# A change to a kernel

A Trainium2 kernel in raw Bass. Each change is traced through the code before it is run; then its result is given, and at the end why.

## The inputs

From the reference program:

~~~python
D_MODEL = 1024
BATCH = 1
SEQ = 256
DEPTH = 2
N_RET_HEADS = 4
RET_HEAD_DIM = 128
RET_WIDTH = N_RET_HEADS * RET_HEAD_DIM
POOL_WINDOWS = (2, 4, 8, 16)
POOL_GROUP_DIM = 128
POOL_WIDTH = len(POOL_WINDOWS) * POOL_GROUP_DIM
MIX_WIDTH = RET_WIDTH + POOL_WIDTH
IN_WIDTH = 4 * RET_WIDTH + POOL_WIDTH
CHUNK = 128
ROPE_BASE = 10000.0
CONV_WIDTH = 31
D_FF = -(-8 * D_MODEL // (3 * 256)) * 256
EPS = 1e-6
N_EVEN = (DEPTH + 1) // 2
N_ODD = DEPTH // 2
N_MIXERS = 2
CONV_WIDTH_2 = 3
HEAD_DIM = 64
N_Q_HEADS = D_MODEL // HEAD_DIM
N_KV_HEADS = 4
GROUP = N_Q_HEADS // N_KV_HEADS
WINDOW = 128
BLOCK = 128
D_FF_2 = ((8 * D_MODEL // 3 + 255) // 256) * 256
QKV_WIDTH = (N_Q_HEADS + 2 * N_KV_HEADS) * HEAD_DIM
N_CONV_LAYERS = (DEPTH + 1) // 2
N_ATTN_LAYERS = DEPTH // 2
_drawn_inputs = setup_inputs
def setup_inputs(seed=0):
    out = dict(first_inputs(seed))
    for name, value in second_inputs(seed + 1).items():
        if name != "x":
            out[name + "_2"] = value
    return out
def setup_inputs(seed=0):
    import zlib
    import numpy as np
    out = dict(_drawn_inputs(seed))
    spreads = {}
    factors = {'conv_b_pw1': 7.315,
     'conv_b_dw': 3.604,
     'conv_ln_b': 7.818,
     'conv_b_pw2': 4.713,
     'attn_q_gain_2': 5.508,
     'attn_k_gain_2': 7.588,
     'attn_sinks_2': 74.83}
    for name, (base, spread) in spreads.items():
        noise = np.random.default_rng([zlib.crc32(name.encode()), seed]).standard_normal(out[name].shape)
        drawn = base * np.exp(spread * noise) if base else spread * noise
        out[name] = __import__('jax').numpy.asarray(drawn.astype(out[name].dtype))
    for name, factor in factors.items():
        out[name] = (out[name] * factor).astype(out[name].dtype)
    return out
~~~

## The kernel

This version passes the check below. Parts that the changes do not touch are left out, as marked.

~~~python
from contextlib import ExitStack
import numpy as np
import concourse.bass as bass
from concourse import mybir
F32 = mybir.dt.float32
F32R = mybir.dt.float32r
I32 = mybir.dt.int32
ALU = mybir.AluOpType
ACT = mybir.ActivationFunctionType
AX = mybir.AxisListType
P = 128
D = 1024
T = 256
KD = D // P
FF = 2816
KF = FF // P
EPS = 1e-6
PIECE = 1024
CHUNK = 2 * PIECE
RAW = 3
RING = 6
SCR = 12032
TAPS = 12
DIAGS = 24
COLS = {}
# ... lines 26 to 29 left out
    COLS[_name] = _at
    _at += _n
NCOL = _at
C_ID, C_DEC, C_NEG, C_COR, C_INV, C_SGN = 0, 128, 128 + 1024, 1536, 1600, 1601
NCONST = 1602
QG, KG, SK, NROW = 0, 64, 128, 144
# ... lines 36 to 41 left out
HALF_PI = float(np.float32(np.pi / 2))
PI_IN = 3.1415925
class Queue:
    def __init__(self, sem):
        self.sem, self.n, self.items, self.seen = sem, 0, [], {}
    def wait(self, *toks):
        for sem, val in toks:
            if self.seen.get(id(sem), 0) < val:
                self.seen[id(sem)] = val
                self.items.append(lambda e, s=sem, v=val: e.wait_ge(s, v))
    def op(self, fn, *toks):
        self.wait(*toks)
        self.n += 1
        self.items.append(lambda e: fn(e).then_inc(self.sem, 1))
        return (self.sem, self.n)
    def raw(self, fn, *toks):
        self.wait(*toks)
        self.items.append(lambda e: fn(e))
# ... lines 60 to 63 left out
    def __init__(self, aps):
        self.aps, self.free, self.i = aps, [[] for _ in aps], -1
# ... lines 66 to 69 left out
def stretch(ap, axis, n):
    shape = list(ap.shape)
    shape.insert(axis, n)
    return ap.unsqueeze(axis).broadcast_to(shape)
def model_kernel(nc, w, poolw, xT, pos, cols, rows, consts, out):
    ctx = ExitStack()
    with ctx:
        def sb(name, shape, dt=F32):
            return ctx.enter_context(nc.sbuf_tensor(name, shape, dt))
        def sem(name):
            return ctx.enter_context(nc.semaphore(name))
        raw_t = sb("raw_t", [P, RAW, CHUNK])
        hi_t = sb("hi_t", [P, RING, PIECE], F32R)
        lo_t = sb("lo_t", [P, RING, PIECE], F32R)
        h = sb("h", [P, KD, T])
        xh = sb("xh", [P, KD, T], F32R)
        xl = sb("xl", [P, KD, T], F32R)
        fh = sb("fh", [P, KF, T], F32R)
        fl = sb("fl", [P, KF, T], F32R)
        cst = sb("cst", [P, NCONST])
        col = sb("col", [P, NCOL])
        row = sb("row", [P, NROW])
        pw = sb("pw", [P, 4, P])
        one = sb("one", [P, P])
        mh = sb("mh", [P, 32])
        rbc = sb("rbc", [P, T])
# ... lines 96 to 103 stand in the diff
        pe = Queue(sem("s_pe"))
        dve = Queue(sem("s_dve"))
        act = Queue(sem("s_act"))
# ... lines 107 to 122 stand in the diff
        pw_in = load(act, "pw", pw[:, :, :], poolw)
        n_pieces = w.shape[0] * 2
        hi_tok, lo_tok, freed = {}, {}, {}
        def load_chunk(c):
            if c >= w.shape[0]:
                return
            if c >= RAW:
# ... lines 130 to 165 stand in the diff
            b = idle.pop(0)
            pe.wait(*bank_free[b])
            return b, banks[:, b, :]
        def free_bank(b, *toks):
            bank_free[b] = list(toks)
            idle.append(b)
        def mm(out_, l, r_, start, stop, inc=False, toks=(), skip=False):
            fn = lambda e: e.matmul(out_, l, r_, start=start, stop=stop, skip_group_check=skip)
            if inc:
                return pe.op(fn, *toks)
            pe.raw(fn, *toks)
        def mm3(out_, wt, a_hi, a_lo, toks, first, last, stationary_w, end=None, skip=False):
# ... lines 178 to 188 left out
        def product(nk, units, a_hi, a_lo, a_tok, evac, hooks=None):
            hooks = hooks or {}
            late = []
            ready = not hooks
            for u, n in enumerate(units):
# ... lines 194 to 199 stand in the diff
                late.append((u, b, ps, tok))
                if u in hooks:
                    ready = hooks[u]() or ready
                if ready:
                    for item in late:
                        evac(*item)
                    late = []
            assert not late
        ones_tok = dve.op(lambda e: e.memset(one[:, :], 1.0))
        mh_tok = pool.op(lambda e: e.memset(mh[:, :], -0.5))
# ... lines 210 to 233 stand in the diff
                         toks=(ss["t"], ones_tok))
            ss["read"] = [tok]
            a = dve.op(lambda e: e.tensor_scalar(st[:, 0, :], ps[:, 0:2], 1.0 / D, EPS, ALU.mult, ALU.add), tok)
            free_bank(b, a)
            c = pool.op(lambda e: e.tensor_tensor(st[:, 1, :], st[:, 0, :], mh[:, 0:2], ALU.pow), a, mh_tok,
                        *rs["st"])
            rs["st"] = []
            rs["pow"] = c
            for i in range(2 if diagonals else 0):
                rs["dg"] = dve.op(lambda e, i=i: e.tensor_scalar(dg[:, i, :], ident, st[:, 1, i:i + 1], None, ALU.mult),
                                  c, cst_in)
        def rms_b(square=False):
            b, ps = bank()
            tok = mm(ps[:, 0:T], one[:, :], dg[:, :, :].rearrange("p a b -> p (a b)"), True, True, inc=True,
                     toks=(rs["dg"],))
            rs["t"] = dve.op(lambda e: e.tensor_copy(rbc[:, :], ps[:, 0:T]), tok, *rs["used"])
            free_bank(b, rs["t"])
# ... lines 251 to 256 stand in the diff
                if extra:
                    extra()
                return True
            return {1: rms_a, 2: last}
# ... lines 261 to 266 stand in the diff
                                                 ALU.subtract), a)
# ... lines 268 to 278 stand in the diff
                tv = t.rearrange("p (a b) -> p a b", a=2)
                a = dve.op(lambda e: e.tensor_tensor(tv, ps.rearrange("p (a b) -> p a b", a=2),
                                                     stretch(rbc[:, :], 1, 2), ALU.mult), tok, rs["t"], *free)
# ... lines 282 to 304 stand in the diff
                return mm3(ps, wt, fh[:, k, :], fl[:, k, :], f_tok[k], n == 0 and j % 2 == 0, n == KD - 1, True,
                           skip=True)
            def outer(self, blocks=8):
                for _ in range(blocks):
                    self.block(self.at, self.done)
                    self.at += 1
                    if self.at == 8:
# ... lines 312 to 333 stand in the diff
            cosr, sinr = scratch(4 * T, T), scratch(5 * T, T)
            qk = scratch(6 * T, 8 * T).rearrange("p (a b) -> p a b", a=8)
            vt = scratch(14 * T, 4 * T).rearrange("p (a b) -> p a b", a=2)
            gs = scratch(18 * T, 4 * T).rearrange("p (a b) -> p a b", a=4)
            UP = 16 + T
            up = scratch(22 * T, 4 * UP).rearrange("p (a b) -> p a b", a=4)
# ... lines 340 to 463 left out
            for half in range(2):
                b, ps = bank()
                for i in range(2):
                    gi = 2 * half + i
                    tok = mm(ps[:, i * T:(i + 1) * T], pw[:, gi, :], y_ap[gi], True, True, inc=True,
                             toks=(pw_in, y_tok[gi]))
                for i in range(2):
                    gi = 2 * half + i
                    a = act.op(lambda e, gi=gi, i=i, ps=ps: e.activation(
                        fh[:, 4 + gi, :], ps[:, i * T:(i + 1) * T], ACT.Copy, scale=colv("pool_s", gi)), tok, col_in)
                for i in range(2):
                    gi = 2 * half + i
                    c = dve.op(lambda e, gi=gi, i=i, ps=ps: e.scalar_tensor_tensor(
                        fl[:, 4 + gi, :], ps[:, i * T:(i + 1) * T], colv("pool_s", gi),
# ... lines 478 to 484 stand in the diff
                b, ps = bank()
                tok = mm(ps, one[:, :], oT[:, 2 * pr:2 * pr + 2, :], True, True, inc=True, toks=(o_tok[pr],))
                a = dve.op(lambda e, pr=pr, ps=ps: e.scalar_tensor_tensor(
                    oT[:, 2 * pr:2 * pr + 2, :], two(ps), -1.0 / P, oT[:, 2 * pr:2 * pr + 2, :], ALU.mult, ALU.add),
                    tok)
# ... lines 490 to 523 left out
        def conformer():
            UP = 32 + T
# ... lines 526 to 583 left out
            def taps():
                u, l, ub, d, diags = todo.pop(0)
                b, ps = bank()
                for n, (i, dgk, k, x) in enumerate(diags):
                    tok = mm(ps[:, 0:T], dgk, ub[:, 2 + k:2 + k + T], n == 0, n == TAPS - 1, inc=True, toks=(x, d))
                    dgr.free[i] = [tok]
                u_r.free[l].append(tok)
                dw_tok[u] = dve.op(lambda e: e.tensor_tensor(dw[:, u, :], ps[:, 0:T], dw[:, u, :], ALU.add), tok,
                                   sums[u])
                free_bank(b, dw_tok[u])
# ... lines 594 to 612 left out
            for i in range(2):
                for j in range(8):
                    tok = mm(ps[:, i:i + 1], dsq[:, j, i * P:(i + 1) * P], one[:, 0:1], j == 0, j == 7,
                             inc=(j == 7), toks=(q_tok[j // 2],))
            a = dve.op(lambda e, ps=ps: e.tensor_scalar(st[:, 0, :], ps[:, 0:2], 1.0 / D, EPS, ALU.mult, ALU.add), tok)
            free_bank(b, a)
            c = pool.op(lambda e: e.tensor_tensor(st[:, 1, :], st[:, 0, :], mh[:, 0:2], ALU.pow), a)
            for i in range(2):
                d = dve.op(lambda e, i=i: e.tensor_scalar(dg[:, i, :], ident, st[:, 1, i:i + 1], None, ALU.mult), c)
# ... lines 622 to 628 stand in the diff
                    q_tok[i])
                for j in (2 * i, 2 * i + 1):
                    s = act.op(lambda e, j=j: e.activation(dsq[:, j, :], dw[:, j, :], ACT.Silu,
                                                           scale=colv("ln_g", j), bias=colv("ln_b", j)), a)
                    put_f(j, dsq[:, j, :], (s,))
# ... lines 634 to 640 stand in the diff
            u_r = Slots([scratch(i * UP, UP) for i in range(2)])
            o0 = 2 * UP
            tb = Slots([scratch(o0 + i * T, T) for i in range(2)])
            tc = Slots([scratch(o0 + 2 * T + i * T, T) for i in range(2)])
            y_r = Slots([scratch(o0 + 4 * T + i * T, T) for i in range(2)])
            pads = [pool.op(lambda e, i=i: e.memset(u_r.aps[i][:, 0:8], 0.0), f_tok[KF - 1][1]) for i in range(2)]
            y_of = {}
            def evac(u, b, ps, tok):
                j = u // 2
                if u % 2 == 0:
                    i, t, free = tb.next()
                    l, ub, ufree = u_r.next()
                    m, y, yfree = y_r.next()
                    a = dve.op(lambda e, t=t: e.tensor_tensor(t, ps[:, 0:T], rb2[:, :], ALU.mult), tok, rs["t"], *free)
                    c = dve.op(lambda e, t=t: e.tensor_tensor(ub[:, 8:UP], ps[:, T:2 * T], t, ALU.mult), a, pads[l],
                               *ufree)
                    free_bank(b, c)
# ... lines 658 to 680 stand in the diff
                o[0] += n
                return scr[:, o[0] - n:o[0]]
            qn = take(2 * D).rearrange("p (a b) -> p a b", a=2)
            kv = take(1024).rearrange("p (a b) -> p a b", a=2)
            kd = take(1024).rearrange("p (a b) -> p a b", a=2)
            qT = take(8 * T).rearrange("p (a b) -> p a b", a=8)
# ... lines 687 to 693 stand in the diff
            r2 = take(32)
            start = f_tok[KF - 1][1]
            g8t = dve.op(lambda e: e.tensor_scalar(g8, row[:, QG:QG + 64], 0.125, None, ALU.mult), row_in, start)
            def project(middle=None):
                bs = [bank(), bank()]
# ... lines 699 to 714 left out
            def heads(ap):
                return ap.rearrange("p (a b) -> p a b", b=64)
# ... lines 717 to 760 left out
            def q_scale(c, qb, q_mm):
                toks = []
                for i in range(2):
                    dst = qn[:, i, c * 512:(c + 1) * 512]
# ... lines 765 to 768 left out
            def q_norm(c, i, tok):
                sq_free = (kd_t[i],) if c == 0 else (q_done[0, i],)
                q_done[c, i] = head_norm(heads(qn[:, i, c * 512:(c + 1) * 512]), 8, (tok, *sq_free),
                                         r2[:, 16 * i:16 * i + 16], heads(sqb[i]), g8, g8t)
            q0 = q_scale(0, *project())
            for i in range(2):
                q_norm(0, i, q0[i])
            q1b, q1_mm = project(k_transposes)
            q_transposes(0)
# ... lines 778 to 792 stand in the diff
                        r = slice(64 * odd, 64 * odd + 64)
                        ps = bs[odd][1]
# ... lines 795 to 800 stand in the diff
                    a = dve.op(lambda e, odd=odd, ps=ps, slope=slope: e.scalar_tensor_tensor(s[:, odd, 1:385], negd, slope, ps[:, 0:384],
                                                                ALU.mult, ALU.add), tok, start, *sc_free[p % 2])
                    free_bank(bs[odd][0], a)
                nm, den = small[p % 2][:, 0:4], small[p % 2][:, 4:8]
                m0 = dve.op(lambda e: e.tensor_reduce(nm[:, 0:2], s[:, :, 0:129], AX.X, ALU.max), a, sunk[p],
                            *small_free[p % 2])
                m1 = dve.op(lambda e: e.tensor_reduce(nm[:, 2:4], s[:, :, 129:386], AX.X, ALU.max), a)
                m = dve.op(lambda e: e.tensor_scalar(nm, nm, -1.0, None, ALU.mult), m0, m1)
                for c in range(4):
                    part, odd = c // 2, c % 2
                    span = s[:, odd, 0:129] if part == 0 else s[:, odd, 129:386]
# ... lines 812 to 817 stand in the diff
                for odd in range(2):
# ... lines 819 to 825 stand in the diff
                        a = dve.op(lambda e, dst=dst, ps=ps: e.tensor_copy(dst, ps[:, 0:384]), tok, *pT_free[p % 2])
                    else:
                        a = act.op(lambda e, dst=dst, ps=ps: e.activation(dst, ps[:, 0:384], ACT.Copy), tok, *pT_free[p % 2])
                    free_bank(b, a)
                    toks.append(a)
                sc_free[p % 2] = [tok]
                pTt[p] = toks
            def values(p):
# ... lines 834 to 911 stand in the diff
        @block.sync
        def _(e):
            sp.play(e)
        @block.gpsimd
        def _(e):
            pool.play(e)
        @block.scalar
        def _(e):
            act.play(e)
        @block.vector
        def _(e):
            dve.play(e)
        @block.tensor
        def _(e):
            pe.play(e)
def kernel(**inputs):
# ... lines 928 to 932 left out
    def tiles(w):
        k, n = w.shape
        return w.reshape(k // 128, 128, n // 128, 128).transpose(1, 2, 0, 3)
# ... lines 936 to 940 left out
    def outer(w, order, n):
        t = tiles(w)[:, :, list(order), :]
        return _np.concatenate([flat(t[:, :, 0:n].transpose(0, 2, 1, 3)), flat(t[:, :, n:])], axis=1)
    def mixed(*parts):
        return flat(_np.stack(parts, axis=2))
# ... lines 946 to 948 left out
    pw1 = a["conv_w_pw1"][0]
    gu2 = a["ffn_w_gate_up_2"]
    def ffn(gate, up, down):
        return [mixed(tiles(gate), tiles(up)), flat(tiles(down))]
# ... lines 953 to 962 stand in the diff
    w = _np.concatenate(parts, axis=1)
    w = _np.ascontiguousarray(w.reshape(128, -1, CHUNK).transpose(1, 0, 2))
    def column(v):
        return _np.asarray(v).reshape(-1, 128).T
    cols = _np.ascontiguousarray(_np.concatenate([
# ... lines 968 to 973 left out
    pos = _np.ascontiguousarray(_np.broadcast_to(a["positions"].reshape(1, 256), (128, 256)))
    xT = _np.ascontiguousarray(a["x"][0].T.reshape(8, 128, 256).transpose(1, 0, 2))
# ... lines 976 to 996 left out
    aps = [nc.dram_tensor(n, v.shape, _mybir.dt.from_np(v.dtype), kind="ExternalInput").ap()
# ... lines 998 to 1003 left out
~~~

## The check

Each version is built for the chip and then run in the instruction-level simulator with its race detector on. The run must end, and the outputs must be finite and agree with the reference within bounds. A version can fail by a data race, a semaphore race, a deadlock, NaN or inf, wrong values, a read of memory that it has not written, or a refusal by the build. The simulator fills memory that was never written with NaN and refuses most reads of bytes that still belong to an earlier tile.

## Change 1, to the kernel above

~~~diff
--- before.py
+++ after.py
@@ -96,8 +96,11 @@
         rb2 = sb("rb2", [P, T])
         ssum = sb("ssum", [P, T])
         sq = sb("sq", [P, 2, T])
-        dg = sb("dg", [P, 2, P])
-        st = sb("st", [P, 2, 2])
+        dg4 = sb("dg", [P, 4, P])
+        dg = dg4[:, 0:2, :]
+        st = sb("st", [P, 6, 2])
+        ssum2 = sb("ssum2", [P, T])
+        gg = sb("gg", [P, KD])
         scr = sb("scr", [P, SCR])
         banks = ctx.enter_context(nc.psum_tensor("banks", [P, 8, 512], F32))
         ident = cst[:, C_ID:C_ID + P]
@@ -107,16 +110,20 @@
         pool = Queue(sem("s_pool"))
         sp = Queue(sem("s_sp"))
         s_raw = [sem(f"s_raw{i}") for i in range(RAW)]
-        s_ld = {n: sem("s_ld_" + n) for n in ("x", "cst", "col", "row", "pw", "pos")}
+        s_ld = {n: sem("s_ld_" + n) for n in ("x0", "x1", "cst", "col", "row", "pw", "pos")}
+        s_first = sem("s_first")
         s_out = sem("s_out")
         def colv(name, i):
             return col[:, COLS[name] + i:COLS[name] + i + 1]
         def load(q, name, dst, src):
             q.raw(lambda e: e.dma_start(dst, src).then_inc(s_ld[name], 16))
             return (s_ld[name], 16)
-        x_in = load(sp, "x", h[:, :, :], xT)
+        col_in = load(act, "col", col[:, :], cols)
+        x_in = [load(sp, "x0", h[:, 0:4, :], xT[:, 0:4, :])]
+        sp.raw(lambda e: e.dma_start(raw_t[:, 0, 0:PIECE], w[0, :, 0:PIECE]).then_inc(s_first, 16))
+        x_in.append(load(sp, "x1", h[:, 4:8, :], xT[:, 4:8, :]))
+        sp.raw(lambda e: e.dma_start(raw_t[:, 0, PIECE:CHUNK], w[0, :, PIECE:CHUNK]).then_inc(s_raw[0], 16))
         cst_in = load(act, "cst", cst[:, :], consts)
-        col_in = load(act, "col", col[:, :], cols)
         row_in = load(act, "row", row[:, :], rows)
         posi = scr[:, 0:T].bitcast(I32)
         pos_in = load(act, "pos", posi, pos)
@@ -130,36 +137,52 @@
                 for p in (2 * (c - RAW), 2 * (c - RAW) + 1):
                     sp.wait(hi_tok[p], lo_tok[p])
             sp.raw(lambda e: e.dma_start(raw_t[:, c % RAW, :], w[c]).then_inc(s_raw[c % RAW], 16))
-        def split(p):
-            if p >= n_pieces:
-                return
-            c, r = p // 2, p % RING
-            src = raw_t[:, c % RAW, (p % 2) * PIECE:(p % 2 + 1) * PIECE]
-            arrived = (s_raw[c % RAW], 16 * (c // RAW + 1))
-            slot_free = [freed[p - RING]] if p >= RING else []
-            hi_tok[p] = act.op(lambda e: e.activation(hi_t[:, r, :], src, ACT.Copy), arrived, *slot_free)
-            lo_tok[p] = dve.op(lambda e: e.tensor_tensor(lo_t[:, r, :], src, hi_t[:, r, :].bitcast(F32), ALU.subtract),
-                               arrived, *slot_free, hi_tok[p])
+        def arrived(p):
+            return (s_first, 16) if p == 0 else (s_raw[p // 2 % RAW], 16 * (p // 2 // RAW + 1))
+        def slot_free(p):
+            return [freed[p - RING]] if p >= RING else []
+        def raw_of(p):
+            return raw_t[:, p // 2 % RAW, (p % 2) * PIECE:(p % 2 + 1) * PIECE]
+        def split_hi(p):
+            hi_tok[p] = act.op(lambda e: e.activation(hi_t[:, p % RING, :], raw_of(p), ACT.Copy), arrived(p),
+                               *slot_free(p))
+        def split_lo(p):
+            lo_tok[p] = dve.op(lambda e: e.tensor_tensor(lo_t[:, p % RING, :], raw_of(p),
+                                                         hi_t[:, p % RING, :].bitcast(F32), ALU.subtract),
+                               arrived(p), *slot_free(p), hi_tok[p])
             if p % 2:
-                load_chunk(c + RAW)
+                load_chunk(p // 2 + RAW)
         class Stream:
             g = 0
+            flushed = 0
             @classmethod
             def take(cls, n):
                 p, r = cls.g // 8, cls.g % 8
                 cls.g += n
-                if r >= 3:
+                if r >= 3 and cls.flushed < p:
+                    cls.flushed = p
                     flush()
                 s = slice(r * P, (r + n) * P)
                 return p, hi_t[:, p % RING, s], lo_t[:, p % RING, s], (r + n == 8)
-        pending = []
+        pending, lo_next, later = [], [], []
         def release(p, tok):
             freed[p] = tok
-            flush()
-            pending.append(p - 1 + RING)
+            if p - 1 + RING < n_pieces:
+                pending.append(p - 1 + RING)
         def flush():
             while pending:
-                split(pending.pop(0))
+                split_hi(pending[0])
+                if lo_next:
+                    split_lo(lo_next.pop(0))
+                lo_next.append(pending.pop(0))
+            if len(freed) >= n_pieces - RING:
+                while lo_next:
+                    split_lo(lo_next.pop(0))
+            if later:
+                later.pop(0)()
+        def drain():
+            while later:
+                later.pop(0)()
         bank_free = [[] for _ in range(8)]
         idle = list(range(8))
         def bank():
@@ -194,6 +217,8 @@
                 b, ps = bank()
                 for t in range(n):
                     for k in range(nk):
+                        if a_tok[k] is None or a_tok[k][1] is None:
+                            drain()
                         wt = Stream.take(1)
                         tok = mm3(ps[:, t * T:(t + 1) * T], wt, a_hi[:, k, :], a_lo[:, k, :], a_tok[k],
                                   k == 0, k == nk - 1, True)
@@ -210,24 +235,37 @@
         x_tok = [None] * KD
         ss = {}
         sqs = Slots([sq[:, 0, :], sq[:, 1, :]])
-        def prep(k, gain, gi, src_tok, square=True, use_x=True):
-            if use_x:
-                a = act.op(lambda e: e.activation(xh[:, k, :], h[:, k, :], ACT.Copy, scale=colv(gain, gi + k)),
-                           *src_tok, col_in)
-                b = dve.op(lambda e: e.scalar_tensor_tensor(xl[:, k, :], h[:, k, :], colv(gain, gi + k),
+        def prep(k, gain, src_tok, put_off, squares=None):
+            x_tok[k] = None
+            a = act.op(lambda e: e.activation(xh[:, k, :], h[:, k, :], ACT.Copy, scale=gain(k)), *src_tok, col_in)
+            def lo():
+                b = dve.op(lambda e: e.scalar_tensor_tensor(xl[:, k, :], h[:, k, :], gain(k),
                                                             xh[:, k, :].bitcast(F32), ALU.mult, ALU.subtract), a)
                 x_tok[k] = (a, b)
-            if square:
+            def square():
+                one_square(k, ssum, "t", src_tok, None)
+                if squares:
+                    one_square(k, ssum2, "t2", src_tok, squares)
+            if put_off:
+                later.append(lo)
+            else:
+                lo()
+            later.append(square)
+        def one_square(k, dst, key, src_tok, scale):
+            by = {} if scale is None else {"scale": scale(k)}
+            if k == 0:
+                ss[key] = act.op(lambda e: e.activation(dst[:, :], h[:, 0, :], ACT.Square, **by), *src_tok,
+                                 *ss.get("read", []))
+            else:
                 i, buf, free = sqs.next()
-                if k == 0:
-                    ss["t"] = act.op(lambda e: e.activation(ssum[:, :], h[:, 0, :], ACT.Square), *src_tok,
-                                     *ss.get("read", []))
-                else:
-                    s = act.op(lambda e: e.activation(buf, h[:, k, :], ACT.Square), *src_tok, *free)
-                    ss["t"] = dve.op(lambda e: e.tensor_tensor(ssum[:, :], ssum[:, :], buf, ALU.add), s, ss["t"])
-                    sqs.free[i] = [ss["t"]]
+                s = act.op(lambda e: e.activation(buf, h[:, k, :], ACT.Square, **by), *src_tok, *free)
+                ss[key] = dve.op(lambda e: e.tensor_tensor(dst[:, :], dst[:, :], buf, ALU.add), s, ss[key])
+                sqs.free[i] = [ss[key]]
+        def gain_of(name, first):
+            return lambda k: colv(name, first + k)
         rs = {"used": [], "st": []}
         def rms_a(diagonals=True):
+            drain()
             b, ps = bank()
             for i in range(2):
                 tok = mm(ps[:, i:i + 1], ssum[:, i * P:(i + 1) * P], one[:, 0:1], True, True, inc=True,
@@ -251,6 +289,29 @@
             rs["used"] = []
             if square:
                 rs["t"] = dve.op(lambda e: e.tensor_tensor(rb2[:, :], rbc[:, :], rbc[:, :], ALU.mult), rs["t"])
+        def double_a():
+            drain()
+            b, ps = bank()
+            for n, sums in enumerate((ssum, ssum2)):
+                for i in range(2):
+                    tok = mm(ps[:, 2 * n + i:2 * n + i + 1], sums[:, i * P:(i + 1) * P], one[:, 0:1], True, True,
+                             inc=True, toks=(ss["t"], ss["t2"]))
+            ss["read"] = [tok]
+            rs["h_read"] = [ss["t"], ss["t2"], x_tok[KD - 1][1]]
+            a = dve.op(lambda e: e.tensor_scalar(st[:, 0, :], ps[:, 0:2], 1.0 / D, EPS, ALU.mult, ALU.add), tok,
+                       rs["pow"])
+            m2 = dve.op(lambda e: e.tensor_scalar(st[:, 2, :], ps[:, 2:4], 1.0 / D, None, ALU.mult))
+            free_bank(b, m2)
+            r1 = pool.op(lambda e: e.tensor_tensor(st[:, 3, :], st[:, 0, :], mh[:, 0:2], ALU.pow), a)
+            t = pool.op(lambda e: e.tensor_tensor(st[:, 4, :], st[:, 3, :], st[:, 3, :], ALU.mult), r1)
+            t = pool.op(lambda e: e.tensor_tensor(st[:, 4, :], st[:, 4, :], st[:, 2, :], ALU.mult), t, m2)
+            t = pool.op(lambda e: e.tensor_scalar(st[:, 4, :], st[:, 4, :], EPS, None, ALU.add), t)
+            t = pool.op(lambda e: e.tensor_tensor(st[:, 5, :], st[:, 4, :], mh[:, 0:2], ALU.pow), t)
+            t = pool.op(lambda e: e.tensor_tensor(st[:, 1, :], st[:, 3, :], st[:, 5, :], ALU.mult), t)
+            for n in range(4):
+                src = st[:, 3 if n < 2 else 1, n % 2:n % 2 + 1]
+                rs["dg"] = dve.op(lambda e, n=n, src=src: e.tensor_scalar(dg4[:, n, :], ident, src, None, ALU.mult),
+                                  t, cst_in, *rs.get("dg_free", []))
         def rms_hooks(square=False, extra=None):
             def last():
                 rms_b(square)
@@ -261,6 +322,13 @@
         def scratch(off, n):
             return scr[:, off:off + n]
         f_tok = [None] * KF
+        def put_hi(k, src, tok):
+            f_tok[k] = (act.op(lambda e: e.activation(fh[:, k, :], src, ACT.Copy), tok), None)
+        def put_lo(k, src):
+            a = f_tok[k][0]
+            f_tok[k] = (a, dve.op(lambda e: e.tensor_tensor(fl[:, k, :], src, fh[:, k, :].bitcast(F32),
+                                                            ALU.subtract), a))
+            return f_tok[k][1]
         def put_f(k, src, toks, n=1):
             a = act.op(lambda e: e.activation(fh[:, k:k + n, :], src, ACT.Copy), *toks)
             b = dve.op(lambda e: e.tensor_tensor(fl[:, k:k + n, :], src, fh[:, k:k + n, :].bitcast(F32),
@@ -268,11 +336,12 @@
             for i in range(n):
                 f_tok[k + i] = (a, b)
             return b
-        def ffn(next_gain, gi, square=True, use_x=True):
+        def ffn(next_gain, squares=None):
             t_ring = Slots([scratch(i * 512, 512) for i in range(3)])
             s_ring = Slots([scratch(1536 + i * T, T) for i in range(2)])
             m_ring = Slots([scratch(2048 + i * T, T) for i in range(2)])
             def up(u, b, ps, tok):
+                f_tok[u] = None
                 i, t, free = t_ring.next()
                 j, s, sfree = s_ring.next()
                 l, m, mfree = m_ring.next()
@@ -282,23 +351,31 @@
                 free_bank(b, a)
                 rs["used"] = [a]
                 c = act.op(lambda e: e.activation(s, t[:, 0:T], ACT.Silu), a, *sfree)
-                d = dve.op(lambda e: e.tensor_tensor(m, s, t[:, T:2 * T], ALU.mult), c, *mfree)
-                t_ring.free[i] = s_ring.free[j] = [d]
-                m_ring.free[l] = [put_f(u, m, (d,))]
+                def gate():
+                    d = dve.op(lambda e: e.tensor_tensor(m, s, t[:, T:2 * T], ALU.mult), c, *mfree)
+                    t_ring.free[i] = s_ring.free[j] = [d]
+                    put_hi(u, m, d)
+                def rest():
+                    m_ring.free[l] = [put_lo(u, m)]
+                later.extend((gate, rest))
             product(KD, [2] * KF, xh, xl, x_tok, up, rms_hooks())
             def down(u, b, ps, tok):
                 a = dve.op(lambda e: e.tensor_tensor(h[:, u, :], ps[:, 0:T], h[:, u, :], ALU.add), tok)
                 free_bank(b, a)
-                prep(u, next_gain, gi, (a,), square, use_x)
+                if next_gain:
+                    prep(u, next_gain, (a,), u < 7, squares)
+                else:
+                    sp.raw(lambda e: e.dma_start(out[:, u, :], h[:, u, :]).then_inc(s_out, 16), a)
             product(KF, [1] * KD, fh, fl, f_tok, down)
         class OutProduct:
-            def __init__(self, order, n_outer, next_gain, gi, bias=None):
+            def __init__(self, order, n_outer, next_gain, bias=None):
                 self.order, self.n_outer = order, n_outer
-                self.next_gain, self.gi, self.bias = next_gain, gi, bias
+                self.next_gain, self.bias = next_gain, bias
                 self.banks, self.done, self.at = None, 0, 0
             def block(self, j, n):
                 if self.banks is None:
                     self.banks = [bank() for _ in range(4)]
+                    drain()
                 k = self.order[n]
                 wt = Stream.take(1)
                 ps = self.banks[j // 2][1][:, (j % 2) * T:(j % 2 + 1) * T]
@@ -312,22 +389,25 @@
                         self.at, self.done = 0, self.done + 1
             def finish(self):
                 while self.done < self.n_outer:
-                    self.outer()
+                    self.outer(8 - self.at)
                 for pair in range(4):
                     for j in (2 * pair, 2 * pair + 1):
                         for n in range(self.n_outer, KD):
                             tok = self.block(j, n)
                     b, ps = self.banks[pair]
                     bias = self.bias
-                    for j in (2 * pair, 2 * pair + 1):
-                        src = ps[:, (j % 2) * T:(j % 2 + 1) * T]
-                        if bias is None:
-                            a = dve.op(lambda e, j=j, src=src: e.tensor_tensor(h[:, j, :], src, h[:, j, :], ALU.add), tok)
-                        else:
+                    pair_h = h[:, 2 * pair:2 * pair + 2, :]
+                    if bias is None:
+                        a = dve.op(lambda e, pair_h=pair_h, ps=ps: e.tensor_tensor(pair_h, ps.rearrange("p (a b) -> p a b", a=2), pair_h,
+                                                             ALU.add), tok)
+                    else:
+                        for j in (2 * pair, 2 * pair + 1):
+                            src = ps[:, (j % 2) * T:(j % 2 + 1) * T]
                             a = dve.op(lambda e, bias=bias, j=j, src=src: e.scalar_tensor_tensor(
                                 h[:, j, :], src, colv(bias, j), h[:, j, :], ALU.add, ALU.add), tok, col_in)
-                        prep(j, self.next_gain, self.gi, (a,))
                     free_bank(b, a)
+                    for j in (2 * pair, 2 * pair + 1):
+                        prep(j, self.next_gain, (a,), pair < 3)
         def retention():
             cos, sin = scratch(0, T), scratch(T, T)
             w0, w1 = scratch(2 * T, T), scratch(3 * T, T)
@@ -478,7 +558,7 @@
                         fh[:, 4 + gi, :].bitcast(F32), ALU.mult, ALU.subtract), a)
                     f_tok[4 + gi] = (a, c)
                 free_bank(b, a, c)
-            product_out = OutProduct((4, 5, 6, 7, 0, 1, 2, 3), 4, "ffn_g", 0)
+            product_out = OutProduct((4, 5, 6, 7, 0, 1, 2, 3), 4, gain_of("ffn_g", 0))
             product_out.outer(4)
             sq_tok, d_tok = [], []
             for pr in range(2):
@@ -622,7 +702,7 @@
             b, ps = bank()
             tok = mm(ps[:, 0:T], one[:, :], dg[:, :, :].rearrange("p a b -> p (a b)"), True, True, inc=True,
                      toks=(d,))
-            product_out = OutProduct(range(KD), 4, "ffn_g", 8, bias="b_pw2")
+            product_out = OutProduct(range(KD), 3, gain_of("ffn_g", 8), bias="b_pw2")
             for i in range(4):
                 a = dve.op(lambda e, i=i, ps=ps: e.tensor_tensor(
                     dw[:, 2 * i:2 * i + 2, :], stretch(ps[:, 0:T], 1, 2), dw[:, 2 * i:2 * i + 2, :], ALU.mult), tok,
@@ -634,7 +714,7 @@
                 if i == 3:
                     free_bank(b, a)
                 if i < 2:
-                    product_out.outer(16)
+                    product_out.outer(8 + 4 * i)
             product_out.finish()
         def short_conv():
             UP = 8 + T
@@ -658,23 +738,46 @@
                     tb.free[i] = [c]
                     d = act.op(lambda e, y=y: e.activation(y, ub[:, 6:6 + T], ACT.Copy, scale=colv("w_c3", j)), c,
                                *yfree)
-                    d = dve.op(lambda e, y=y: e.scalar_tensor_tensor(y, ub[:, 7:7 + T], colv("w_c3", 8 + j), y,
-                                                                ALU.mult, ALU.add), d)
-                    d = dve.op(lambda e, y=y: e.scalar_tensor_tensor(y, ub[:, 8:8 + T], colv("w_c3", 16 + j), y,
-                                                                ALU.mult, ALU.add), d)
-                    u_r.free[l] = [d]
-                    y_of[j] = (m, y, d)
+                    def taps():
+                        f = dve.op(lambda e: e.scalar_tensor_tensor(y, ub[:, 7:7 + T], colv("w_c3", 8 + j), y,
+                                                                    ALU.mult, ALU.add), d)
+                        f = dve.op(lambda e: e.scalar_tensor_tensor(y, ub[:, 8:8 + T], colv("w_c3", 16 + j), y,
+                                                                    ALU.mult, ALU.add), f)
+                        u_r.free[l] = [f]
+                        y_of[j] = (m, y, f)
+                    later.append(taps)
                 else:
+                    if j not in y_of:
+                        drain()
                     m, y, yt = y_of[j]
                     i, t, free = tc.next()
                     a = dve.op(lambda e, t=t: e.tensor_tensor(t, ps[:, 0:T], rbc[:, :], ALU.mult), tok, rs["t"], *free)
                     free_bank(b, a)
                     rs["used"] = [a]
-                    c = dve.op(lambda e, t=t, y=y: e.tensor_tensor(t, t, y, ALU.mult), a, yt)
-                    y_r.free[m] = [c]
-                    tc.free[i] = [put_f(j, t, (c,))]
-            product(KD, [2, 1] * KD, xh, xl, x_tok, evac, rms_hooks(square=True))
-            OutProduct(range(KD), 4, "ffn2_g", 0).finish()
+                    def gate():
+                        c = dve.op(lambda e: e.tensor_tensor(t, t, y, ALU.mult), a, yt)
+                        y_r.free[m] = [c]
+                        put_hi(j, t, c)
+                    def rest():
+                        tc.free[i] = [put_lo(j, t)]
+                        res[j] = dve.op(lambda e: e.scalar_tensor_tensor(h[:, j, :], h[:, j, :], colv("fin_g", j),
+                                                                         r1b, ALU.mult, ALU.mult),
+                                        rs["r1b"], *rs["h_read"])
+                    later.extend((gate, rest))
+            res = {}
+            r1b = scratch(SCR - T, T)
+            def double_b():
+                b, ps = bank()
+                tok = mm(ps, one[:, :], dg4[:, :, :].rearrange("p a b -> p (a b)"), True, True, inc=True,
+                         toks=(rs["dg"],))
+                rs["r1b"] = dve.op(lambda e: e.tensor_copy(r1b, ps[:, 0:T]), tok)
+                t = dve.op(lambda e: e.tensor_copy(rbc[:, :], ps[:, T:2 * T]), *rs["used"])
+                rs["used"] = []
+                free_bank(b, t)
+                rs["t"] = dve.op(lambda e: e.tensor_tensor(rb2[:, :], rbc[:, :], rbc[:, :], ALU.mult), t)
+                return True
+            product(KD, [2, 1] * KD, xh, xl, x_tok, evac, {1: double_a, 3: double_b})
+            OutProduct(range(KD), 3, gain_of("ffn2_g", 0)).finish()
         def attention():
             o = [0]
             def take(n):
@@ -687,7 +790,6 @@
             kT = take(4 * T).rearrange("p (a b) -> p a b", a=4)
             sc = [take(2 * 386).rearrange("p (a b) -> p a b", a=2) for _ in range(2)]
             pT = [take(768).rearrange("p (a b) -> p a b", a=2) for _ in range(2)]
-            on = [take(T) for _ in range(2)]
             small = [take(8) for _ in range(2)]
             g8 = take(64)
             r1 = take(32)
@@ -778,15 +880,16 @@
             q1 = q_scale(1, q1b, q1_mm)
             rs["st"] = [q1[1]]
             negd = cst[:, C_NEG:C_NEG + 384]
-            sunk, exps, pTt, ont = {}, {}, {}, {}
-            sc_free, pT_free, on_free, small_free = [[], []], [[], []], [[], []], [[], []]
+            sunk, exps, normed, pTt, val_bank = {}, {}, {}, {}, {}
+            sc_free, pT_free, small_free = [[], []], [[], []], [[], []]
             def put_sinks(p):
                 s = sc[p % 2]
                 both = row[:, SK + 2 * p:SK + 2 * p + 2]
                 sunk[p] = pool.op(lambda e: e.tensor_copy(s[:, :, 0:386:385], stretch(both, 2, 2)), row_in, start,
                                   *sc_free[p % 2])
+            sc_bank = {}
             def scores(p):
-                s, g = sc[p % 2], p // 2
+                g = p // 2
                 bs = [bank(), bank()]
                 for part in range(2):
                     for odd in range(2):
@@ -795,6 +898,10 @@
                         dst, q_ap = (ps[:, 0:P], qT[r, p, 0:P]) if part == 0 else (ps[:, P:3 * P], qT[r, p, P:T])
                         k_ap = kT[r, g, 0:P] if part == 0 else kT[r, g, :]
                         tok = mm(dst, q_ap, k_ap, True, True, inc=True, toks=(qT_t[p // 2], kT_t[g // 2]))
+                sc_bank[p] = bs, tok
+            def softmax(p):
+                s = sc[p % 2]
+                bs, tok = sc_bank[p]
                 for odd in range(2):
                     slope = float(2.0 ** (-8.0 * (2 * p + odd + 1) / 16))
                     ps = bs[odd][1]
@@ -812,6 +919,16 @@
                     x = act.op(lambda e, c=c, span=span: e.activation(span, span, ACT.Exp, bias=nm[:, c:c + 1],
                                                       accum_out=den[:, c:c + 1]), m)
                 exps[p] = x
+            def divide(p):
+                s = sc[p % 2]
+                den = small[p % 2][:, 4:8]
+                a = dve.op(lambda e: e.reciprocal(den, den), exps[p])
+                for c in range(4):
+                    part, odd = c // 2, c % 2
+                    span = s[:, odd, 1:129] if part == 0 else s[:, odd, 129:385]
+                    x = dve.op(lambda e, c=c, span=span: e.tensor_scalar(span, span, den[:, c:c + 1], None, ALU.mult), a)
+                small_free[p % 2] = [x]
+                normed[p] = x
             def weigh(p):
                 s = sc[p % 2]
                 toks = []
@@ -819,7 +936,7 @@
                     b, ps = bank()
                     for part in range(3):
                         src = s[:, odd, 1 + part * P:1 + (part + 1) * P]
-                        tok = pe.op(lambda e, part=part, ps=ps, src=src: e.transpose(ps[:, part * P:(part + 1) * P], src, ident), exps[p],
+                        tok = pe.op(lambda e, part=part, ps=ps, src=src: e.transpose(ps[:, part * P:(part + 1) * P], src, ident), normed[p],
                                     cst_in)
                     dst = pT[p % 2][:, odd, :]
                     if odd:
@@ -834,78 +951,76 @@
                 g = p // 2
                 vs = [kv[:, m_, 256 + 64 * g:256 + 64 * g + 64] for m_ in range(2)]
                 b, ps = bank()
+                pr = [pT[p % 2][:, :, k * P:(k + 1) * P] for k in range(3)]
+                two = [ps[0:64, k * T:(k + 1) * T].rearrange("p (a b) -> p a b", a=2) for k in range(2)]
+                mm(two[0], vs[0], pr[0], True, True, toks=(*pTt[p], *kvt))
+                mm(two[1], vs[0], pr[1], True, False)
+                tok = mm(two[1], vs[1], pr[2], False, True, inc=True)
+                pT_free[p % 2] = [tok]
+                val_bank[p] = b, ps, tok
+            def outputs(p):
+                b, ps, tok = val_bank[p]
+                by_head = ps[0:64, :].rearrange("p (a h b) -> p a h b", a=2, h=2)
                 for odd in range(2):
-                    pr = [pT[p % 2][:, odd, k * P:(k + 1) * P] for k in range(3)]
-                    lo, up = ps[:, odd * 64:odd * 64 + 64], ps[:, P + odd * 64:P + odd * 64 + 64]
-                    mm(lo, pr[0], vs[0], True, True, toks=(*pTt[p], *kvt))
-                    mm(up, pr[1], vs[0], True, False)
-                    tok = mm(up, pr[2], vs[1], False, True, inc=True)
-                pT_free[p % 2] = [tok]
-                den = small[p % 2][:, 4:8]
-                a = dve.op(lambda e: e.reciprocal(den, den), exps[p])
-                dst = on[p % 2]
-                a = dve.op(lambda e: e.tensor_tensor(heads(dst), heads(ps[:, 0:T]), stretch(den, 2, 64), ALU.mult),
-                           tok, a, *on_free[p % 2])
-                free_bank(b, a)
-                small_free[p % 2] = [a]
-                ont[p] = a
-            def outputs(p):
-                b, ps = bank()
-                for i in range(2):
-                    src = on[p % 2][:, i * P:(i + 1) * P]
-                    tok = pe.op(lambda e, i=i, src=src: e.transpose(ps[:, i * P:(i + 1) * P], src, ident), ont[p])
-                on_free[p % 2] = [tok]
-                c = put_f(p, ps[:, 0:T], (tok,))
+                    r = slice(64 * odd, 64 * odd + 64)
+                    dst = fh[r, p, :].rearrange("p (a b) -> p a b", a=2)
+                    a = act.op(lambda e, dst=dst, odd=odd: e.activation(dst, by_head[:, :, odd, :], ACT.Copy), tok)
+                for odd in range(2):
+                    r = slice(64 * odd, 64 * odd + 64)
+                    hi = fh[r, p, :].bitcast(F32).rearrange("p (a b) -> p a b", a=2)
+                    dst = fl[r, p, :].rearrange("p (a b) -> p a b", a=2)
+                    c = dve.op(lambda e, dst=dst, hi=hi, odd=odd: e.tensor_tensor(dst, by_head[:, :, odd, :], hi, ALU.subtract), a)
                 free_bank(b, c)
-            product_out = OutProduct(range(KD), 6, "ffn2_g", 8)
+                f_tok[p] = (a, c)
+            product_out = OutProduct(range(KD), 6, gain_of("ffn2_g", 8))
             put_sinks(0)
             put_sinks(1)
             scores(0)
             q_transposes(1)
+            softmax(0)
             for p in range(8):
+                divide(p)
                 if p < 7:
                     scores(p + 1)
-                if p < 2:
-                    q_norm(1, p, q1[p])
                 weigh(p)
                 if p < 6:
                     put_sinks(p + 2)
+                if p >= 2:
+                    product_out.outer(4)
+                values(p)
+                if p < 7:
+                    softmax(p + 1)
+                if p < 2:
+                    q_norm(1, p, q1[p])
                 if p == 2:
                     q_transposes(2)
                     q_transposes(3)
                 if p >= 2:
                     product_out.outer(4)
-                values(p)
-                if p >= 2:
-                    product_out.outer(4)
                 outputs(p)
             product_out.finish()
-        for c in range(RAW):
-            load_chunk(c)
+        load_chunk(1)
+        load_chunk(2)
         for k in range(KD):
-            prep(k, "mix_g", 0, (x_in,))
-        for p in range(RING - 1):
-            split(p)
+            prep(k, gain_of("mix_g", 0), (x_in[k // 4],), False)
+            if k % 4 == 3:
+                split_hi(k // 4)
+                split_lo(k // 4)
+        drain()
+        for p in range(2, RING - 1):
+            split_hi(p)
+            split_lo(p)
+        gg_tok = dve.op(lambda e: e.tensor_tensor(gg[:, :], col[:, COLS["fin_g"]:COLS["fin_g"] + KD],
+                                                  col[:, COLS["mix2_g"]:COLS["mix2_g"] + KD], ALU.mult), col_in)
+        act.wait(gg_tok)
         retention()
-        ffn("mix_g", 8)
+        ffn(gain_of("mix_g", 8))
         conformer()
-        ffn("mix_g", 0, use_x=False)
-        rms_a()
-        rms_b()
-        sqk = rs["t"]
-        for k in range(KD):
-            a = dve.op(lambda e, k=k: e.scalar_tensor_tensor(h[:, k, :], h[:, k, :], colv("fin_g", k), rbc[:, :],
-                                                             ALU.mult, ALU.mult), sqk, ss["t"])
-            rs["used"] = [a]
-            prep(k, "mix2_g", 0, (a,))
+        ffn(lambda k: gg[:, k:k + 1], squares=gain_of("fin_g", 0))
         short_conv()
-        ffn("mix2_g", 8)
+        ffn(gain_of("mix2_g", 8))
         attention()
-        outs = []
-        def last_prep(k, gain, gi, src_tok, square, use_x):
-            sp.raw(lambda e: e.dma_start(out[:, k, :], h[:, k, :]).then_inc(s_out, 16), *src_tok)
-        prep = last_prep
-        ffn("", 0)
+        ffn(None)
         sp.wait((s_out, 16 * KD))
         assert Stream.g == 8 * n_pieces
         block = ctx.enter_context(nc.Block())
@@ -953,10 +1068,10 @@
     parts = [flat(tiles(w_in[:, 0:1024])), flat(strips(w_in[:, 1024:1536])), flat(tiles(w_in[:, 2048:2560])),
              flat(tiles(w_in[:, 1536:2048])), outer(a["mix_w_out"][0], (4, 5, 6, 7, 0, 1, 2, 3), 4)]
     parts += ffn(a["ffn_w_gate"][0], a["ffn_w_up"][0], a["ffn_w_down"][0])
-    parts += [mixed(tiles(pw1[:, 0:1024]), tiles(pw1[:, 1024:2048])), outer(a["conv_w_pw2"][0], range(8), 4)]
+    parts += [mixed(tiles(pw1[:, 0:1024]), tiles(pw1[:, 1024:2048])), outer(a["conv_w_pw2"][0], range(8), 3)]
     parts += ffn(a["ffn_w_gate"][1], a["ffn_w_up"][1], a["ffn_w_down"][1])
     parts += [mixed(tiles(c_in[:, 0:1024]), tiles(c_in[:, 2048:3072]), tiles(c_in[:, 1024:2048])),
-              outer(a["conv_w_out_2"][0], range(8), 4)]
+              outer(a["conv_w_out_2"][0], range(8), 3)]
     parts += ffn(gu2[0][:, 0:2816], gu2[0][:, 2816:], a["ffn_w_down_2"][0])
     parts += [flat(strips(qkv[:, 1024:1536])), flat(strips(qkv[:, 0:1024])), outer(a["attn_w_o_2"][0], range(8), 6)]
     parts += ffn(gu2[1][:, 0:2816], gu2[1][:, 2816:], a["ffn_w_down_2"][1])
~~~

### Trace

1. Hunks in order.
 - Buffers: `dg4`, `st` (6 rows), `ssum2`, `gg`.
 - Loads: `x0`/`x1`, `s_first` for half of chunk 0.
 - `split` becomes `split_hi`/`split_lo`, with lists `lo_next` and `later`; `flush` pops one `later` item, `drain` pops all.
 - `product`: a drain when an operand token is missing.
 - `prep`/`one_square`: deferred low halves and squares. `rms_a` drains; `double_a` is new.
 - `put_hi`/`put_lo`. `ffn`: `gate` and `rest` deferred.
 - `OutProduct`: a drain, paired adds. Retention and conformer: constructor arguments, outer count 3.
 - `short_conv`: deferred `taps`, `gate`, `rest`; `res` scales `h`; `double_b`.
 - Attention: `divide` before the transposes, values produced transposed, `on` removed.
 - Main sequence and weight packing: order and counts.

2. First loads. `arrived(0)` is `(s_first, 16)`. `arrived(1)` is `(s_raw[0], 16)`, raised by the second half of chunk 0. Chunk 3 uses the same semaphore up to 32, and `load_chunk(3)` is called from `split_lo(1)`, behind waits on `hi_tok` and `lo_tok` of pieces 0 and 1. One DMA is in flight per semaphore, which agrees with the Trainium skill's DMA page on one semaphore per in-flight slot.

3. Does the lag of `split_lo` leave a piece without a token? Release of piece p queues p+5. The flush inside piece p+1 emits hi(p+5) and lo(p+4). Piece 5 gets hi during piece 1 and lo during piece 2, before use. At the end, `len(freed) >= n_pieces - RING` empties `lo_next` right after hi(n-2) and again after hi(n-1). Every wait names an operation emitted earlier, so no cycle forms here.

4. Deferred `lo` of `prep`: can attention's `project`, partly left out, meet `x_tok[k] is None`? In `down` each unit takes 22 blocks. If its stream starts on a piece boundary, flushes fall at positions 3 modulo 8: units 1 to 7 get 3, 2, 3, 3, 3, 2, 3. Each evacuation adds two items, so the `lo` of unit 6 is popped within unit 7, and unit 7 is not put off. All eight tokens exist by then.

5. `ffn`, first trips. `product(KD, [2] * KF, ..., rms_hooks())` has hooks at 1 and 2. `ready` starts False; `rms_a` returns nothing and `last` returns True. So units 0, 1 and 2 wait in `late` and are evacuated back to back at u = 2 by `for item in late: evac(*item)`. No `Stream.take` lies between these calls, hence no flush, and `up` calls no drain. `rms_a` drained earlier, at u = 1, before any `gate` was queued.

6. Rings in those three calls. `s_ring` has two slots: `for i in range(2)`. Two slots cannot give three live users distinct buffers, so at least one is reused by the third call; round robin gives unit 0 slot 0, unit 1 slot 1, unit 2 slot 0. The slot's free list is set only by `t_ring.free[i] = s_ring.free[j] = [d]` inside `gate`. `gate` now sits in `later`. When `up(2)` calls `s_ring.next()`, `gate` of unit 0 has not been emitted, so `sfree` holds nothing about it.

7. Consequence on the engines. ScalarE for unit 2 emits `c = act.op(... activation(s, t[:, 0:T], ACT.Silu), a, *sfree)`, writing slot 0 after waiting only for unit 2's own multiply. VectorE's `gate` for unit 0 emits `tensor_tensor(m, s, t[:, T:2 * T])`, reading slot 0 and waiting for unit 0's `c` only. It is emitted later, at the first flush in unit 3.

8. Does another wait order the two? In that flush, `split_hi(pending[0])` goes to ScalarE and `split_lo(lo_next.pop(0))` to VectorE. The latter waits for the hi token of the preceding piece, emitted on ScalarE during unit 2's matmuls, before unit 2's Silu. Its other waits name a piece released earlier and an older DMA. VectorE therefore has no wait reaching unit 2's Silu, and that Silu has no wait reaching the `gate` read. The engines have independent streams and synchronise only by semaphores (the Trainium skill's architecture page). The write and the read of slot 0 are unordered. Even if the order settled one way, unit 0 would be gated with unit 2's Silu, because the read is emitted after the overwriting instruction and nothing holds that instruction back.

9. Does it heal? Unit 3 has 16 takes, two pieces, two flushes: `gate` and `rest` of unit 0. `up(3)` then takes slot 1, while `gate` of unit 1 is still queued. Unit 4 pops unit 1's pair and `up(4)` takes slot 0 with unit 2's gate queued. The backlog stays at two units, so the middle trips repeat the fault. `t_ring` has three slots and is safe: `up(3)` reuses slot 0 after `gate` 0 was emitted. `m_ring` also reuses slot 0 with a stale list, but its write is on VectorE behind `rest` of unit 1, whose wait for its own ScalarE read reaches back through `gate` of unit 1 to `rest` of unit 0. Only `s_ring` fails.

10. `short_conv` has the same pattern: is it also broken? The odd evacuation runs `if j not in y_of: drain()`, so `taps` of j is emitted before the next even unit takes `u_r`, and the FIFO puts `gate` and `rest` of j-1 before it. The rings hold. `OutProduct.block` drains before the first `f_tok` use. `res` writes `h` behind `rs["h_read"]`, which covers both square sums and the last low half.

11. `double_a` and `double_b`: `st[:, 3]` is r1 and `st[:, 1]` is r1·r2; `dg4` holds their diagonals and one 512-column product fills one bank. `gg` is written before `act.wait(gg_tok)`. These close.

12. Attention. At p = 2 the banks in use are 4 for `OutProduct`, 2 for scores and 1 for values, within 8. `divide` waits for `exps[p]` and the transposes for `normed[p]`. In `outputs` VectorE has one PSUM input at partition 0 and one SBUF input at partition 0 or 64, so there are no two SBUF inputs in different quadrants. `outer` runs 48 blocks for six k, each after its `f_tok`. Packing counts 3 and 3 match the constructors.

13. Weighing: the first fault met is the `s_ring` reuse in the first `ffn`, present on every schedule because no semaphore connects the Silu of unit 2 with the gate of unit 0. It would also give wrong values, but the race detector should meet the unordered pair first. The forecast is a data race in SBUF scratch.

Verdict before the run: it fails with a data race (chance of passing: 5 in 100).

### Result

The version failed with a data race.

~~~text
RaceCondition: Single-core race (core 0)
WRITE(scr) without proper synchronization with prior op READ(scr) which is DVE instruction #161, but this WRITE is only synchronized with DVE instructions through #159.
Prior Instruction I-3259 : DVE TensorTensor wait:S[s_act]>=85 out=[dt.float32@scr_set+2048:[[12032, 128], [1, 256]]] in=[dt.float32@scr_set+1536:[[12032, 128], [1, 256]], dt.float32@scr_set+256:[[12032, 128], [1, 256]]] op=AluOpType.mult  update:S[s_dve]++1
Current Instruction I-1266 : ACT Activation wait:S[s_dve]>=159 out=[dt.float32@scr_set+1536:[[12032, 128], [1, 256]]] in=[dt.float32@scr_set+1024:[[12032, 128], [1, 256]], 0, 1, 0] func=ActivationFunctionType.Silu  update:S[s_act]++1
~~~

## Trying a fix

Steps 6 to 8 found it. The message's I-3259 is unit 0's `gate`, DVE #161, reading `s` at 1536; I-1266 is unit 2's Silu, reading `t` at 1024 and rewriting 1536 behind DVE #159. `s_ring` needs a third slot, as `t_ring` has.

~~~diff
--- before.py
+++ after.py
@@ -339,6 +339,6 @@
         def ffn(next_gain, squares=None):
             t_ring = Slots([scratch(i * 512, 512) for i in range(3)])
-            s_ring = Slots([scratch(1536 + i * T, T) for i in range(2)])
-            m_ring = Slots([scratch(2048 + i * T, T) for i in range(2)])
+            s_ring = Slots([scratch(1536 + i * T, T) for i in range(3)])
+            m_ring = Slots([scratch(2304 + i * T, T) for i in range(2)])
             def up(u, b, ps, tok):
                 f_tok[u] = None
~~~

Units 0 to 2 get separate `s` slots. Two flushes in unit 3 emit `gate` and `rest` of unit 0 before `up(3)` reuses slot 0, and the pace holds afterwards. `m_ring` stays ordered through `rest`. The area now ends at 2816 of 12032; a left-out phase could still own 2560 to 2816, though product dependencies likely cover it. A fault hidden in later phases is the larger risk, but a pass is likelier. Chance of passing: 77 in 100.

The patched version passed the check.

The pass confirms that a third `s` slot removes the race, and that the check meets no further fault; the patched version was not run on a chip. It cures the fault: three held units get separate slots, while `gate` and `rest` stay deferred. It gives up `T` more columns of scratch. The forecast's worry about 2560 to 2816 rests on left-out lines. The spacing still depends on two flushes per unit.

## Why change 1 failed

The rule comes from the code's waits and the Trainium skill's architecture page: engines synchronise only through semaphores, so a slot that one compute engine reads may be rewritten by another only where a wait or an explicit drain, alone or together with an engine's own order, puts the write after the last read. Before the change the gate multiply was emitted inside `up` and set the free list before the next unit asked for a slot. A chip could be harmed: unit 0 could be gated with unit 2's Silu (not run).

The trace in hindsight. Steps 5 to 8 decided it: three evacuations together, two slots, a free list set only in the deferred `gate`. The last sentence of step 8 leans on emission order, which orders nothing between two engines: unit 0 is gated with unit 2's Silu only if the write comes first. For the same reason "It would also give wrong values" in step 13 is too strong: it could. The recount gives flushes 3, 2, 3, 3, 3, 2, 3 for units 1 to 7 in step 4, and 48 outer blocks in step 12. Step 4 assumed that the stream starts on a piece boundary; step 6's round robin rests on the left-out body of `Slots`, which the printed addresses bear out. The patched version settles, for the simulator, that steps 10 to 12 hide no fault that its check meets, and that the `t_ring` and `m_ring` reuse of step 9 passes it.

To carry over. When a change defers the instruction that records a ring slot's release, count how many units can take slots before that deferred work is emitted, including units that hooks hold back and evacuate together, and compare with each ring's slots. Where a ring has fewer slots, look for another order that puts the rewrite after the last read, as `m_ring` has through the waits of `rest`.
